# A change to a kernel

A Trainium2 kernel in Tile. Each change is traced through the code before it is run; then its result is given, and at the end why.

## The inputs

From the reference program:

~~~python
D_MODEL = 1024
BATCH = 1
SEQ = 256
DEPTH = 2
GRID_W = 64
CTX_LEN = 256
D_FF = 2816
N_SUB = 3
N_MOD = 3 * N_SUB
FFN_HALF = 0.5
NORM_EPS = 1e-6
ROPE_THETA = 10000.0
DEEP_ALPHA = (2 * DEPTH) ** 0.25
DEEP_BETA = (8 * DEPTH) ** -0.25
A_HEADS = 8
A_KV = 2
A_HD = 64
WINDOW = 128
BLOCK = 128
B_HEADS = 4
B_DK = 128
B_DV = 128
CONV_K = 5
CHUNK = 64
C_HEADS = 8
C_KV = 2
C_HD = 128
Q_BLOCK = 128
N_EVEN = (DEPTH + 1) // 2
N_ODD = DEPTH // 2
A_Q = A_HEADS * A_HD
A_KVW = A_KV * A_HD
B_QK = B_HEADS * B_DK
B_VW = B_HEADS * B_DV
B_QKV = 2 * B_QK + B_VW
AB_SIZES = (A_Q, A_KVW, A_KVW, B_QKV, B_VW, B_HEADS, B_HEADS, B_HEADS, B_HEADS)
AB_IN = A_Q + 2 * A_KVW + B_QKV + B_VW + 4 * B_HEADS
AB_OUT = A_Q + B_VW
C_IN = C_HEADS * C_HD + 2 * C_KV * C_HD
C_OUT = C_HEADS * C_HD
kernel_name = 'hybrid_dit_window_delta_axial_gqa'
_drawn_inputs = setup_inputs
def setup_inputs(seed: int = 0) -> dict:
    key = jax.random.key(seed)
    ks = jax.random.split(key, 24)
    f32 = jnp.float32
    nrm = lambda k, shape, sc: jax.random.normal(k, shape, f32) * sc
    dt = jnp.exp(jax.random.uniform(ks[13], (N_EVEN, 2, B_HEADS), f32, np.log(1e-3), np.log(1e-1)))
    return {
        'x': nrm(ks[0], (BATCH, SEQ, D_MODEL), 1.0),
        'c': nrm(ks[1], (BATCH, D_MODEL), 1.0),
        'ctx': nrm(ks[2], (BATCH, CTX_LEN, D_MODEL), 1.0),
        'c_ctx': nrm(ks[3], (D_MODEL,), 1.0),
        'ada_w': nrm(ks[4], (DEPTH, D_MODEL, N_MOD * D_MODEL), 0.5 * D_MODEL ** -0.5),
        'ada_b': nrm(ks[5], (DEPTH, N_MOD * D_MODEL), 0.02),
        'ln_g': 1.0 + nrm(ks[6], (DEPTH, N_SUB, D_MODEL), 0.02),
        'ln_b': nrm(ks[7], (DEPTH, N_SUB, D_MODEL), 0.02),
        'ffn_w_gu': nrm(ks[8], (DEPTH, 2, D_MODEL, 2 * D_FF), D_MODEL ** -0.5),
        'ffn_w_down': nrm(ks[9], (DEPTH, 2, D_FF, D_MODEL), DEEP_BETA * D_FF ** -0.5),
        'ab_w_in': nrm(ks[10], (N_EVEN, D_MODEL, AB_IN), D_MODEL ** -0.5),
        'ab_conv_w': nrm(ks[11], (N_EVEN, CONV_K, B_QKV), CONV_K ** -0.5),
        'ab_a_log': jnp.log(jax.random.uniform(ks[12], (N_EVEN, 2, B_HEADS), f32, 1.0, 16.0)),
        'ab_dt_bias': dt + jnp.log(-jnp.expm1(-dt)),
        'ab_gnorm': 1.0 + nrm(ks[14], (N_EVEN, B_DV), 0.02),
        'ab_sink': nrm(ks[15], (N_EVEN, A_HEADS), 0.5),
        'ab_w_out': nrm(ks[16], (N_EVEN, AB_OUT, D_MODEL), DEEP_BETA * AB_OUT ** -0.5),
        'c_w_in': nrm(ks[17], (N_ODD, D_MODEL, C_IN), D_MODEL ** -0.5),
        'c_q_norm': 1.0 + nrm(ks[18], (N_ODD, C_HD), 0.02),
        'c_k_norm': 1.0 + nrm(ks[19], (N_ODD, C_HD), 0.02),
        'c_w_out': nrm(ks[20], (N_ODD, C_OUT, D_MODEL), DEEP_BETA * C_OUT ** -0.5),
    }
def setup_inputs(seed=0):
    import zlib
    import numpy as np
    out = dict(_drawn_inputs(seed))
    spreads = {}
    factors = {'ctx': 5.439,
     'c_ctx': 2.86,
     'ada_b': 7.157,
     'ab_a_log': 7.827,
     'ab_dt_bias': 4.274,
     'ab_gnorm': 29.69,
     'ab_sink': 64.0,
     'c_q_norm': 25.892,
     'c_k_norm': 24.262}
    for name, (base, spread) in spreads.items():
        noise = np.random.default_rng([zlib.crc32(name.encode()), seed]).standard_normal(out[name].shape)
        drawn = base * np.exp(spread * noise) if base else spread * noise
        out[name] = __import__('jax').numpy.asarray(drawn.astype(out[name].dtype))
    for name, factor in factors.items():
        out[name] = (out[name] * factor).astype(out[name].dtype)
    return out
~~~

## The kernel

This version passes the check below. Parts that the changes do not touch are left out, as marked.

~~~python
from contextlib import ExitStack, contextmanager
import numpy as np
import concourse.bass as bass
import concourse.tile as tile
from concourse import mybir
from concourse._compat import with_exitstack
from concourse.masks import make_identity
F32 = mybir.dt.float32
F32R = mybir.dt.float32r
AF = mybir.ActivationFunctionType
ALU = mybir.AluOpType
AX = mybir.AxisListType
PSUM = bass.MemoryType.PSUM
DRAM = bass.MemoryType.DRAM
D = 1024
KD = 8
TOK = 512
LAT = 256
DFF = 2816
NFF = 22
HFF = 11
EPS = 1e-6
ALPHA = 4.0 ** 0.25
WR_BUFS = 2
CORE, EXT = 2, 4
LAT_TAGS = ("gu", "gu", "gu", "x")
class Backbone:
    def __init__(self, ctx, tc, io):
        self.ctx, self.tc, self.nc, self.io = ctx, tc, tc.nc, io
        pool = lambda name, bufs=1, **kw: ctx.enter_context(tc.tile_pool(name=name, bufs=bufs, **kw))
        self.pool = pool
        self.const = pool("const")
        self.res = pool("res")
        self.wts = pool("wts", reuse_waits="tile")
        self.dram = pool("dram", space=DRAM)
        self.chain, self.pending, self.ctx_tag, self.lnpool = None, None, "dn", None
        self.lat_tags = LAT_TAGS
    def new_ht(self):
        self.hi = self.res.tile([128, KD, TOK], F32R, tag="hthi", name="ht_hi")
        self.lo = self.res.tile([128, KD, TOK], F32R, tag="htlo", name="ht_lo")
    def phase_pool(self, name):
        return self.tc.tile_pool(name=name, bufs=1, reuse_waits="tile")
    @contextmanager
    def psum(self, **bufs):
        with self.tc.tile_pool(name="ps", bufs=1, space=PSUM, reuse_waits="tile") as self.ps:
            self.ps_bufs = bufs
            yield
    def bank(self, tag, name=None):
        return self.ps.tile([128, 512], F32, tag=tag, name=name or tag, bufs=self.ps_bufs[tag])
    def setup(self):
        nc, c, io = self.nc, self.const, self.io
        self.ident = c.tile([128, 128], F32, name="ident")
        make_identity(nc, self.ident)
        self.mhalf = c.tile([128, 16], F32, name="mhalf")
        nc.gpsimd.memset(self.mhalf, -0.5)
        self.phalf = c.tile([128, 16], F32, name="phalf")
        nc.gpsimd.memset(self.phalf, 0.5)
        self.st = c.tile([128, KD, 32], F32, name="st")
        nc.gpsimd.memset(self.st, 0.0)
        self.cols = c.tile([128, 18, KD, 2], F32, name="cols")
        self.lncol = c.tile([128, 2, 6, KD], F32, name="lncol")
        self.r = self.res.tile([128, 4, D], F32, tag="r", name="r")
        self.new_ht()
        self.gsc = self.dram.tile([6, 2, D], F32, name="gsc")
        cc = c.tile([16, 128], F32, name="cc")
# ... lines 66 to 68 left out
        pt = self.bank("x")
# ... lines 70 to 73 left out
        lg = c.tile([96, 128], F32, name="lg")
        nc.scalar.dma_start(out=lg[0:48], in_=io["ln_g"].rearrange("a b (k p) -> (a b k) p", p=128))
        nc.scalar.dma_start(out=lg[48:96], in_=io["ln_b"].rearrange("a b (k p) -> (a b k) p", p=128))
        pt = self.bank("x")
        nc.tensor.transpose(out=pt[:, 0:96], in_=lg, identity=self.ident[:96, :96])
        nc.vector.tensor_copy(out=self.lncol.rearrange("p a b k -> p (a b k)"), in_=pt[:, 0:96])
    def ada_steps(self, u, startup=False):
        nc, io = self.nc, self.io
# ... lines 82 to 84 left out
        def begin():
            br = self.adp.tile([128, 512], F32, tag="br", name="br", bufs=1)
            nc.gpsimd.memset(br, 0.0)
            for g in range(4):
                l, s = ls[g // 2]
                o = s * D + (g % 2) * 512
                nc.gpsimd.dma_start(
                    out=br[32 * g:32 * g + 2, :], in_=io["ada_b"][l, o:o + 512].partition_broadcast(2)
                )
            state["br"] = br
            state["pt"] = self.bank("x", "pada")
        def step(k):
            if k == 0:
                begin()
            if startup and k >= 2 and k < 6:
                wa = self.wts.tile([128, 2048], F32, tag="wr", name="wa", bufs=WR_BUFS)
            else:
                wa = self.adp.tile([128, 2048], F32, tag="wa", name="wa", bufs=2)
# ... lines 103 to 120 left out
        def end():
            rows = self.adp.tile([128, 512], F32, tag="rows", name="rows", bufs=1)
            nc.vector.tensor_tensor(out=rows, in0=state["pt"], in1=state["br"], op=ALU.add)
# ... lines 124 to 143 left out
    def load_gate(self, sub, lat_only=False):
        nc = self.nc
        self.gate = self.row.tile([128, 2, D], F32, tag="gate", name="gate", bufs=1)
        for j in range(1 if lat_only else 2):
            nc.gpsimd.dma_start(
                out=self.gate[:, j, :], in_=self.gsc[sub, j, :].partition_broadcast(128)
            )
    def load_ln(self, sub):
        nc, io = self.nc, self.io
        l, s = divmod(sub, 3)
        self.lnr = (self.lnpool or self.row).tile([128, 2, D], F32, tag="gate", name="lnr", bufs=1)
        for i, n in enumerate(("ln_g", "ln_b")):
            d = nc.gpsimd.dma_start(out=self.lnr[:, i, :], in_=io[n][l, s].partition_broadcast(128))
            self.after(d, [self.last_add])
    def mod_cols(self, sub):
# ... lines 159 to 161 left out
        A = self.const.tile([128, KD, 2], F32, tag="mA", name="mA", bufs=2)
        B = self.const.tile([128, KD, 2], F32, tag="mB", name="mB", bufs=2)
# ... lines 164 to 203 left out
    def h32(self):
        if self.lnpool:
            return self.sp.tile([128, 1024], F32, tag="ws", name="h32", bufs=2)[:, 0:LAT]
        return self.row.tile([128, LAT], F32, tag="h32", name="h32", bufs=3)
    def norm_tb(self, tb):
        nc = self.nc
        x = self.r[:, tb, :]
        st = self.const.tile([128, 2, 6], F32, tag="bns", name="bns", bufs=4)
        for h in range(2):
            nc.vector.bn_stats(out=st[:, h, :], in_=x[:, h * 512:(h + 1) * 512])
        mv = self.const.tile([128, 4], F32, tag="mv", name="mv", bufs=4)
# ... lines 215 to 219 left out
        )
    def affine_tb(self, tb, after):
        nc = self.nc
        x = self.r[:, tb, :]
        i = nc.gpsimd.tensor_tensor(out=x, in0=x, in1=self.lnr[:, 0, :], op=ALU.mult)
        self.after(i, [after])
        nc.gpsimd.tensor_tensor(out=x, in0=x, in1=self.lnr[:, 1, :], op=ALU.add)
    def load_w(self, src, eng=None):
        a, b = src.shape[1], src.shape[2]
        t = self.wts.tile([128, 2048], F32, tag="wr", name="wr", bufs=WR_BUFS)
        v = t[:, 0:a * b].rearrange("p (a b) -> p a b", a=a)
        (eng or self.nc.sync).dma_start(out=v, in_=src)
        return v
    def split_w(self, raw, ext=False, eng=None):
        a, b = raw.shape[1], raw.shape[2]
        nc = self.nc
        x, bufs = ("e", EXT) if ext else ("c", CORE)
        pool = self.wts
        if ext not in (True, False):
            pool, x, bufs = ext, "", 2
        hi = pool.tile([128, 1024], F32R, tag="wh" + x, name="wh", bufs=bufs)
        lo = pool.tile([128, 1024], F32R, tag="wl" + x, name="wl", bufs=bufs)
        hv = hi[:, 0:a * b].rearrange("p (a b) -> p a b", a=a)
        lv = lo[:, 0:a * b].rearrange("p (a b) -> p a b", a=a)
        nc.scalar.activation(out=hv, in_=raw, func=AF.Copy)
        (eng or nc.vector).tensor_tensor(out=lv, in0=raw, in1=hv.bitcast(F32), op=ALU.subtract)
        return hv, lv
    def link(self, inst):
        if self.chain is not None:
            if self.chain:
                self.after(inst, self.chain[-1:])
            self.chain.append(inst)
    def mm3(self, out, lhs, rhs, start, stop):
        nc = self.nc
        self.link(nc.tensor.matmul(out=out, lhsT=lhs[0], rhs=rhs[0], start=start, stop=False))
        self.link(nc.tensor.matmul(out=out, lhsT=lhs[0], rhs=rhs[1], start=False, stop=False))
        self.link(nc.tensor.matmul(out=out, lhsT=lhs[1], rhs=rhs[0], start=False, stop=stop))
    def proj(self, pt, hv, lv, rg, m=128):
        t0, t1 = rg
        for k in range(KD):
            self.mm3(
                pt[0:m, t0:t1], (hv[:, k, 0:m], lv[:, k, 0:m]),
                (self.hi[:, k, t0:t1], self.lo[:, k, t0:t1]), k == 0, k == KD - 1,
            )
    def ffn(self, sub, tail, lat_only=False, fill=()):
        nc, io, tc = self.nc, self.io, self.tc
# ... lines 266 to 268 left out
        NT = LAT if lat_only else TOK
        fill = list(fill)
        fp = self.fp
        raws = {}
        def weights(ch):
            p = ch // 2
            if p not in raws:
                raws.clear()
                raws[p] = [self.load_w(wgu[:, :, o + 256 * p:o + 256 * p + 256]) for o in (0, DFF)]
            cc = (ch % 2) * 128
            return [self.split_w(raws[p][q][:, :, cc:cc + 128], ch % 3 > 0) for q in range(2)]
        def evac(c, pts):
            sg = fp.tile([128, NT], F32, tag="sg", name="sg", bufs=2)
            nc.scalar.activation(out=sg, in_=pts[0][:, :NT], func=AF.Silu)
            nc.vector.tensor_tensor(out=sg, in0=sg, in1=pts[1][:, :NT], op=ALU.mult)
            nc.scalar.activation(out=h_hi[:, c, :], in_=sg, func=AF.Copy)
            nc.vector.tensor_tensor(out=h_lo[:, c, :], in0=sg, in1=h_hi[:, c, :].bitcast(F32), op=ALU.subtract)
            for _ in range(2):
                if fill:
                    fill.pop(0)()
        parts = ((0, 6), (6, 14), (14, 22))
        for n, (c0, c1) in enumerate(parts):
            h_hi = fp.tile([128, 8, NT], F32R, tag="hhi", name="hhi")
            h_lo = fp.tile([128, 8, NT], F32R, tag="hlo", name="hlo")
# ... lines 293 to 313 left out
    def down_weights(self, w, k0, k1, dh, plan):
        ws = []
        for a in range(k0, k1, 4):
            raw = self.load_w(w[:, a:min(a + 4, k1), dh * 512:(dh + 1) * 512])
            for b in range(a, min(a + 4, k1), 2):
                hv, lv = self.split_w(raw[:, b - a:b - a + 2, :], plan[b // 2] == "e")
                ws += [(hv[:, x, :], lv[:, x, :]) for x in range(hv.shape[1])]
        return ws
    def down_begin(self, w, h_hi, h_lo, order):
        ws = self.down_weights(w, 0, 4, 0, "cc")
        pts = [self.bank("dn", f"pdn{t}") for t in range(4)]
        for t in order:
            for kc in range(4):
                sl = slice(t * 128, (t + 1) * 128)
                self.mm3(pts[t], (h_hi[:, kc, sl], h_lo[:, kc, sl]), ws[kc], kc == 0, False)
        return pts, order
# ... lines 330 to 361 left out
    def add_y(self, pt, t, dh, mul, first):
# ... lines 363 to 365 left out
        tm = self.row.tile([128, 512], F32, tag="tm", name="tm", bufs=2)
# ... lines 367 to 375 left out
    def load_x(self):
        nc, io = self.nc, self.io
        nc.scalar.dma_start(out=self.r[:, 0:2, :], in_=io["x"][0].rearrange("(t p) d -> p t d", p=128))
        nc.scalar.dma_start(out=self.r[:, 2:4, :], in_=io["ctx"][0].rearrange("(t p) d -> p t d", p=128))
    def boundary(self, sub, streams=(0, 1), affine=(0, 1)):
        def norm(half):
            for tb in (2 * half, 2 * half + 1):
                self.norm_tb(tb)
        def rows(last):
            self.load_ln(sub)
            for j in affine:
                for tb in (2 * j, 2 * j + 1):
                    self.affine_tb(tb, last)
        def context():
            norm(1)
            rows(self.transpose_tb(1))
# ... lines 392 to 407 left out
    def start_context(self):
        f, self.pending = self.pending, None
        if f:
            f()
    def finish(self, sub, out):
        nc = self.nc
        V = nc.vector
        def tail(tb, operands):
# ... lines 416 to 420 left out
            st = self.const.tile([128, 2, 6], F32, tag="bns", name="bns", bufs=4)
            for h in range(2):
                V.bn_stats(out=st[:, h, :], in_=x[:, h * 512:(h + 1) * 512])
            mv = self.const.tile([128, 4], F32, tag="mv", name="mv", bufs=4)
# ... lines 425 to 437 left out
        return tail
    def ffn_phase(self, sub, fill=(), lat_only=False, pre=None, tail=None):
        with self.phase_pool("ada") as self.adp, self.phase_pool("ffn") as self.fp, self.phase_pool("row") as self.row, \
                self.psum(gu=3, x=1, dn=4):
            if pre:
                pre()
            self.ffn(sub, tail, lat_only, fill)
    def ab_setup(self):
        nc, io, c, P = self.nc, self.io, self.const, 128
        self.identR = c.tile([P, P], F32R, name="identR")
        nc.vector.tensor_copy(out=self.identR, in_=self.ident)
        self.maskR = c.tile([P, 2, P], F32R, name="maskR")
        self.tri = c.tile([P, 2, P], F32, name="tri")
        tmp = self.row.tile([P, 512], F32, tag="tm", name="tm", bufs=2)[:, 0:P]
# ... lines 452 to 463 left out
        self.ones = c.tile([P, P], F32, name="ones")
        nc.gpsimd.memset(self.ones, 1.0)
        self.sel = c.tile([64, 8], F32R, name="sel")
        V = nc.vector
# ... lines 468 to 470 left out
        cw = self.row.tile([P, 512], F32, tag="tm", name="tm", bufs=2)[0:60, 0:P]
        nc.scalar.dma_start(out=cw, in_=io["ab_conv_w"][0].rearrange("j (k p) -> (j k) p", p=P))
        pt = self.bank("x", "pcw")
        nc.tensor.transpose(out=pt[:, 0:60], in_=cw, identity=self.ident[:60, :60])
        self.cw = c.tile([P, 5, 12], F32, name="cwc")
        nc.vector.tensor_copy(out=self.cw.rearrange("p j k -> p (j k)"), in_=pt[:, 0:60])
        self.hd = c.tile([P, 2, 8], F32, name="hd")
        nc.gpsimd.dma_start(out=self.hd[:, 0], in_=io["ab_a_log"][0].rearrange("d h -> (d h)").partition_broadcast(P))
        nc.gpsimd.dma_start(out=self.hd[:, 1], in_=io["ab_dt_bias"][0].rearrange("d h -> (d h)").partition_broadcast(P))
        self.gn = c.tile([P, 1], F32, name="gn")
        nc.gpsimd.dma_start(out=self.gn, in_=io["ab_gnorm"][0].rearrange("(p o) -> p o", o=1))
        self.sink = c.tile([P, 8], F32, name="sink")
        nc.gpsimd.dma_start(out=self.sink, in_=io["ab_sink"][0].partition_broadcast(P))
    @contextmanager
    def temps(self, **bufs):
        with self.phase_pool("tmp") as self.tp:
            self.tp_bufs = bufs
            yield
    def tmp(self, tag):
        return self.tp.tile([128, 512], F32, tag=tag, name=tag, bufs=self.tp_bufs[tag])
    def sm(self, shape, name):
        return self.abc.tile(shape, F32, name=name)
    def ab_gates(self, w):
        nc, P = self.nc, 128
        sm = self.sm
        V = nc.vector
# ... lines 497 to 499 left out
        def project(hv, lv):
            pt = self.bank("g", "pg")
            self.proj(pt, hv, lv, (0, TOK), m=16)
            state["gf"] = self.tmp("m")[0:16, :]
            V.tensor_copy(out=state["gf"], in_=pt[0:16, :])
# ... lines 505 to 552 left out
        def rows():
            pt = self.bank("r", "pgr")
            for tb in range(4):
                nc.tensor.transpose(
                    out=pt[0:8, tb * P:(tb + 1) * P], in_=self.gc[:, tb, :], identity=self.ident
                )
            self.gr = self.tp.tile([64, 512], F32R, tag="gr", name="gr", bufs=1)
            nc.gpsimd.memset(self.gr.bitcast(F32), 0.0)
            V.tensor_copy(out=self.gr[0:8, :], in_=pt[0:8, :])
            V.tensor_tensor(
                out=self.gr[32:40, :], in0=pt[0:8, :], in1=self.gr[0:8, :].bitcast(F32), op=ALU.subtract
            )
        def exps():
            nc.scalar.activation(out=self.egl, in_=self.egl, func=AF.Exp)
            nc.scalar.activation(out=self.ekt, in_=self.ekt, func=AF.Exp)
            nc.scalar.activation(out=self.negegc, in_=self.gc, func=AF.Exp)
            V.tensor_scalar(out=self.negegc, in0=self.negegc, scalar1=-1.0, scalar2=None, op0=ALU.mult)
            V.tensor_tensor(out=self.aek, in0=self.a2, in1=self.ekt, op=ALU.mult)
        return project, scalars, sums, rows, exps
    def ab_conv(self, pt, ch, dst):
        nc = self.nc
        a = self.tmp("cacc")
        w = lambda j: self.cw[:, j, ch:ch + 1]
        nc.scalar.activation(out=a, in_=pt, func=AF.Copy, scale=w(2))
        av = a.rearrange("p (s t) -> p s t", s=2)
        pv = pt.rearrange("p (s t) -> p s t", s=2)
        for j in (0, 1, 3, 4):
            o = j - 2
            t0, t1 = max(0, -o), LAT - max(0, o)
            nc.vector.scalar_tensor_tensor(
                out=av[:, :, t0:t1], in0=pv[:, :, t0 + o:t1 + o], scalar=w(j), in1=av[:, :, t0:t1],
                op0=ALU.mult, op1=ALU.add,
            )
        nc.scalar.activation(out=dst, in_=a, func=AF.Silu)
    def ab_tok(self, src, name):
        pt = self.bank("x", name)
        for tb in range(4):
            self.nc.tensor.transpose(
                out=pt[:, tb * 128:(tb + 1) * 128], in_=src[:, tb * 128:(tb + 1) * 128], identity=self.ident
            )
        return pt
    def ab_ssq(self, pt, out):
        nc = self.nc
        sq = self.tmp("sq")
        for tb in range(4):
            sl = slice(tb * 128, (tb + 1) * 128)
            nc.scalar.activation(out=sq[:, sl], in_=pt[:, sl], func=AF.Square, accum_out=out[:, tb:tb + 1])
    def ab_pow(self, out, in_, e):
        nc = self.nc
        n = int(np.prod(in_.shape[1:]))
        ex = {-0.5: self.mhalf, 0.5: self.phalf}[e]
        nc.gpsimd.tensor_tensor(out=out, in0=in_, in1=ex[:, 0:n].rearrange("p (t h) -> p t h", h=in_.shape[2]), op=ALU.pow)
    def ab_proj(self):
        nc, io, P = self.nc, self.io, 128
        V = nc.vector
        w = io["ab_w_in"][0].rearrange("(k p) f -> p k f", p=P)
        L = self.long
        self.skT = skT = L.tile([P, 4, TOK], F32, name="skT")
        self.sqT = sqT = L.tile([P, 2, 4, TOK], F32, name="sqT")
        self.skt = skt = L.tile([P, 4, 4, P], F32, name="skt")
# ... lines 613 to 619 left out
        jobs += [(2304 + P * h, 0) for h in range(4)] + [(1792 + P * h, 0) for h in range(4)]
        ws, raws = [], {}
        def need(n):
            while len(ws) <= min(n, len(jobs) - 1):
                c0, ext = jobs[len(ws)]
                if c0 == 2816:
                    ws.append(self.split_w(self.load_w(w[:, :, c0:c0 + 16]), True))
                    continue
                p = c0 - (c0 % 256)
                if p not in raws:
                    raws.clear()
                    raws[p] = self.load_w(w[:, :, p:p + 256])
                eng = nc.gpsimd if c0 < 1280 or c0 >= 1792 and c0 < 2304 else None
                ws.append(self.split_w(raws[p][:, :, c0 - p:c0 - p + P], bool(ext), eng))
            return ws[min(n, len(jobs) - 1)]
        def chunk(n, tag="pm"):
            need(n + 1)
            pt = self.bank(tag, "pproj")
            self.proj(pt, *ws[n], (0, TOK))
            return pt
        def k_tok(h):
            pk = self.ab_tok(skT[:, h, :], "pkt")
            nc.scalar.activation(out=skt[:, :, h, :], in_=pk.rearrange("p (t x) -> p t x", t=4), func=AF.Copy)
            self.ab_ssq(pk, ssk[:, :, h])
        def q_tok(h):
            self.ab_ssq(self.ab_tok(sqT[:, 0, h, :], "pqt"), ssq[:, :, h])
        project, scalars, sums, rows, exps = self.ab_gates(w)
        self.rope = self.abc.tile([P, 2, 2, 32], F32, name="ropea")
        nc.gpsimd.dma_start(out=self.rope, in_=io["rope_a"].rearrange("(t p) c f -> p t c f", p=P))
        need(3)
        pts = []
        for n in range(4):
            pts.append(self.bank("r" if n > 1 else "pm", "pproj"))
            self.proj(pts[n], *ws[n], (0, LAT))
        self.start_context()
        nc.gpsimd.dma_start(out=self.xs, in_=self.r)
        for n in range(4):
            need(4 + n // 2)
            self.proj(pts[n], *ws[n], (LAT, TOK))
            self.ab_conv(pts[n], 4 + n, skT[:, n, :])
            if n:
                k_tok(n - 1)
        self.vt = vt = L.tile([P, 4, 4, P], F32, tag="gate", name="vt", bufs=1)
        project(*need(4))
        scalars()
        k_tok(3)
        V.tensor_scalar(out=ssk, in0=ssk, scalar1=EPS, scalar2=None, op0=ALU.add)
        self.ab_pow(rk, ssk, -0.5)
        self.ab_pow(rki, ssk, 0.5)
        for h in range(4):
            pt = chunk(5 + h, "pm" if h else "q")
            self.ab_conv(pt, h, sqT[:, 0, h, :])
            if h:
                q_tok(h - 1)
# ... lines 674 to 682 left out
                rows()
        for h in range(4):
            pt = chunk(9 + h)
            zt = self.tmp("m")
            nc.scalar.activation(out=zt, in_=pt, func=AF.Copy)
            nc.sync.dma_start(out=self.zscr[h], in_=zt)
            if h == 0:
                q_tok(3)
# ... lines 691 to 693 left out
        self.ab_pow(self.rq, ssq, -0.5)
        V.tensor_scalar(out=self.rq, in0=self.rq, scalar1=float(P) ** -0.5, scalar2=None, op0=ALU.mult)
        self.ab_solve_begin()
        vTs = []
        def v_tok(h):
            pv = self.ab_tok(vTs[h], "pvt")
            V.tensor_tensor(
                out=vt[:, :, h, :], in0=pv.rearrange("p (t x) -> p t x", t=4),
                in1=rki[:, :, h].unsqueeze(2).to_broadcast([P, 4, P]), op=ALU.mult,
            )
        for h in range(4):
            pt = chunk(13 + h)
            vTs.append(self.tmp("vT"))
            self.ab_conv(pt, 8 + h, vTs[h])
            zt = self.tmp("m")
            nc.sync.dma_start(out=zt, in_=self.zscr[h])
            nc.scalar.activation(out=zt, in_=zt, func=AF.Silu)
            nc.sync.dma_start(out=self.zscr[h], in_=zt)
            if h:
                v_tok(h - 1)
        return lambda: v_tok(3)
    def ab_gram(self, h):
        nc, P = self.nc, 128
        V = nc.vector
        skT, sqT = self.skT, self.sqT
        atp = self.wts.tile([P, 2, 4, P], F32R, tag="whe", name="AT", bufs=EXT).bitcast(F32)
        ptp = self.wts.tile([P, 2, 4, P], F32R, tag="wle", name="PT", bufs=EXT).bitcast(F32)
# ... lines 721 to 723 left out
        for tb in range(4):
            sl = slice(tb * P, (tb + 1) * P)
            nc.tensor.matmul(out=pG[:, sl], lhsT=skT[:, h, sl], rhs=skT[:, h, sl], start=True, stop=True)
            nc.tensor.matmul(out=pQ[:, sl], lhsT=skT[:, h, sl], rhs=sqT[:, 0, h, sl], start=True, stop=True)
# ... lines 728 to 736 left out
        for d in (1, 0):
            u = 4 * d + h
            pr = prs[1 - d]
            nc.tensor.matmul(
                out=pr.rearrange("p (t x) -> p t x", t=4), lhsT=self.identR,
                rhs=self.maskR[:, d].unsqueeze(1).to_broadcast([P, 4, P]),
                start=False, stop=True, skip_group_check=True,
            )
            E = self.tmp("E")
            E3 = E.rearrange("p (t x) -> p t x", t=4)
            for tb in range(4):
                nc.scalar.activation(
                    out=E3[:, tb, :], in_=pr[:, tb * P:(tb + 1) * P], func=AF.Exp, bias=self.neggc[:, tb, u:u + 1]
                )
            for tb in range(4):
# ... lines 752 to 761 left out
            for b in range(4):
                s32 = slice(32 * b, 32 * b + 32)
                nc.sync.dma_start(
                    out=self.scr_out[u, :, b].rearrange("t j i -> j t i"), in_=src[s32, :, s32]
                )
                nc.gpsimd.memset(self.AT[u][s32, :, s32], 0.0)
    def ab_solve_begin(self):
        nc, P = self.nc, 128
        W = self.sp.tile([P, 32, 32], F32, tag="ws", name="W", bufs=2)
        X = self.sp.tile([P, 32, 32], F32, tag="ws", name="X", bufs=2)
        nc.gpsimd.memset(X, 0.0)
        nc.gpsimd.memset(X.rearrange("p a b -> p (a b)")[:, ::33], 1.0)
        nc.sync.dma_start(out=W.rearrange("p a b -> p (a b)"), in_=self.scr_out.rearrange("u t b j i -> (u t b) (j i)"))
        self.W, self.X, self.solved = W, X, 0
    def ab_solve(self, n):
        nc, P = self.nc, 128
        V, W, X = nc.vector, self.W, self.X
        for j in range(self.solved, min(self.solved + n, 31)):
            m, k = j + 1, 31 - j
            pv = self.aw.tile([P, 256], F32, tag="prd", name="prd", bufs=1)[:, 0:m * k].rearrange("p (a b) -> p a b", a=m)
            V.tensor_tensor(
                out=pv, in0=X[:, 0:m, j:j + 1].to_broadcast([P, m, k]),
                in1=W[:, j:j + 1, j + 1:32].to_broadcast([P, m, k]), op=ALU.mult,
            )
            V.tensor_tensor(out=X[:, 0:m, j + 1:32], in0=X[:, 0:m, j + 1:32], in1=pv, op=ALU.subtract)
            self.solved = j + 1
            if j == 30:
                nc.sync.dma_start(
                    out=self.scr_in.rearrange("u t b j i -> (u t b) (j i)"), in_=X.rearrange("p a b -> p (a b)")
                )
    def ab_attn_proj(self, last):
        nc, io, P = self.nc, self.io, 128
        V = nc.vector
        w = io["ab_w_in"][0].rearrange("(k p) f -> p k f", p=P)
        ar = self.res.tile([P, 8, TOK], F32, tag="r", name="ar")
        self.qT, self.kz = ar[:, 0:4], ar[:, 4:8]
        self.va_tok = self.abc.tile([P, 4, 2, 64], F32, name="va_tok")
        rope = self.rope
        for v in range(4):
            z = slice(64, P) if v % 2 == 0 else slice(0, 64)
            nc.gpsimd.memset(self.kz[z, v, :], 0.0)
        tmp = lambda: self.aw.tile([P, 512], F32, tag="m", name="m", bufs=3)
        def rot(dst, src, tb, n):
            if tb >= 2:
                nc.scalar.activation(out=dst, in_=src, func=AF.Copy)
                return
            co, si = (rope[:, tb, i, :].unsqueeze(1).to_broadcast([P, n, 32]) for i in range(2))
            t = tmp()
            t1 = t[:, 0:32 * n].rearrange("p (h x) -> p h x", h=n)
            t2 = t[:, 256:256 + 32 * n].rearrange("p (h x) -> p h x", h=n)
            x1, x2 = src[:, :, 0:32], src[:, :, 32:64]
            V.tensor_tensor(out=t1, in0=x1, in1=co, op=ALU.mult)
            V.tensor_tensor(out=t2, in0=x2, in1=si, op=ALU.mult)
            V.tensor_tensor(out=dst[:, :, 0:32], in0=t1, in1=t2, op=ALU.subtract)
            V.tensor_tensor(out=t1, in0=x1, in1=si, op=ALU.mult)
            V.tensor_tensor(out=t2, in0=x2, in1=co, op=ALU.mult)
            V.tensor_tensor(out=dst[:, :, 32:64], in0=t1, in1=t2, op=ALU.add)
        def weights(p):
            raw = self.load_w(w[:, :, 256 * p:256 * p + 256])
            return [self.split_w(raw[:, 4 * x:4 * x + 4, :], self.aw if p == 0 else False) for x in range(2)]
        order = (2, 0, 1)
        ws = {2: weights(2)}
        done = [last]
        for n, p in enumerate(order):
            for tb in range(4):
                sl = slice(tb * P, (tb + 1) * P)
                if tb == 1 and n < 2:
                    ws[order[n + 1]] = weights(order[n + 1])
                pt = self.bank("pm", "pat")
                for k in range(KD):
                    hv, lv = ws[p][k // 4]
                    self.mm3(
                        pt[:, 0:256], (self.hi[:, k, sl], self.lo[:, k, sl]),
                        (hv[:, k % 4, :], lv[:, k % 4, :]), k == 0, k == KD - 1,
                    )
                if p < 2:
                    q = tmp()[:, 0:256]
                    rot(q.rearrange("p (h x) -> p h x", h=4), pt[:, 0:256].rearrange("p (h x) -> p h x", h=4), tb, 4)
                    def finish(p=p, sl=sl, q=q):
                        pq = self.bank("x", "pqT")
                        for c in range(2):
                            nc.tensor.transpose(
                                out=pq[:, c * P:(c + 1) * P], in_=q[:, c * P:(c + 1) * P], identity=self.ident
                            )
                        nc.scalar.activation(
                            out=self.qT[:, 2 * p:2 * p + 2, sl], in_=pq[:, 0:256].rearrange("p (c x) -> p c x", c=2),
                            func=AF.Copy,
                        )
                else:
                    nc.scalar.activation(
                        out=self.va_tok[:, tb].rearrange("p a b -> p (a b)"), in_=pt[:, P:2 * P], func=AF.Copy
                    )
                    t = tmp()[:, 0:P]
                    rot(t.rearrange("p (h x) -> p h x", h=2), pt[:, 0:P].rearrange("p (h x) -> p h x", h=2), tb, 2)
                    def finish(sl=sl, t=t):
                        pk = self.bank("x", "pkT")
                        nc.tensor.transpose(out=pk[:, 0:P], in_=t, identity=self.ident)
                        for v in range(4):
                            src = slice(64 * (v // 2), 64 * (v // 2) + 64)
                            dst = slice(64 * (v % 2), 64 * (v % 2) + 64)
                            if v % 3:
                                nc.scalar.activation(out=self.kz[dst, v, sl], in_=pk[src, 0:P], func=AF.Copy)
                            else:
                                V.tensor_copy(out=self.kz[dst, v, sl], in_=pk[src, 0:P])
                done.pop()()
                done.append(finish)
                self.ab_solve(3)
        self.ab_solve(31)
        done.pop()()
    def split_o(self, c, sl, src):
        nc = self.nc
        nc.scalar.activation(out=self.hi[:, c, sl], in_=src, func=AF.Copy)
        nc.vector.tensor_tensor(
            out=self.lo[:, c, sl], in0=src, in1=self.hi[:, c, sl].bitcast(F32), op=ALU.subtract
        )
    def attn_a(self):
        nc, P = self.nc, 128
        V = nc.vector
        items = [(tb, h) for tb in (2, 3, 0, 1) for h in range(8)]
        state = {}
        def scores(tb, h):
            sl = slice(tb * P, (tb + 1) * P)
            k0 = 0 if tb < 2 else LAT
            nk = TOK - k0
            s = self.bank("dn", "pS")[:, 0:nk]
            nc.tensor.matmul(
                out=s, lhsT=self.qT[:, h // 2, sl], rhs=self.kz[:, 2 * (h // 4) + h % 2, k0:TOK], start=True, stop=True
            )
            if tb < 2:
                m0 = P * (1 - tb)
                nc.tensor.matmul(
                    out=s[:, m0:m0 + P], lhsT=self.identR, rhs=self.maskR[:, 1 - tb],
                    start=False, stop=True, skip_group_check=True,
                )
            st = self.abc.tile([P, 8], F32, tag="ast", name="ast", bufs=6)
# ... lines 897 to 908 left out
        def turn(tb, h):
            pe, nb, b0 = state[tb, h]
            pP = self.bank("dn", "pP")
            for b in range(nb):
                nc.tensor.transpose(out=pP[:, b * P:(b + 1) * P], in_=pe[:, b * P:(b + 1) * P], identity=self.ident)
            pT = self.tmp("pT")[:, 0:nb * P]
            if h % 2:
                nc.scalar.activation(out=pT, in_=pP[:, 0:nb * P], func=AF.Copy)
            else:
                V.tensor_copy(out=pT, in_=pP[:, 0:nb * P])
            state[tb, h] = (pT, nb, b0)
        def values(tb, h):
# ... lines 921 to 925 left out
            for b in range(nb):
                nc.tensor.matmul(
                    out=pO[64 * half:64 * half + 64, 0:P], lhsT=self.va_tok[:, b0 + b, kv, :],
                    rhs=pT[:, b * P:(b + 1) * P], start=(b == 0), stop=(b == nb - 1),
                    tile_position=(0, 64 * half),
                )
            if half:
                self.split_o(h // 2, slice(tb * P, (tb + 1) * P), pO[:, 0:P])
        def slot(i):
            if i < 32:
                scores(*items[i])
            if 0 <= i - 2 < 32:
                turn(*items[i - 2])
            if 0 <= i - 3 < 32:
                values(*items[i - 3])
        return [lambda i=i: slot(i) for i in range(35)]
    def delta_inverse(self):
        nc, P = self.nc, 128
        V = nc.vector
        flat = lambda t: t.rearrange("p t x -> p (t x)")
        cube = lambda t: t.rearrange("p (t x) -> p t x", t=4)
        self.xv = self.tp.tile([P, 4, 512], F32, name="xv")
        nc.gpsimd.memset(self.xv, 0.0)
        state = {}
        units = [4 * d + h for h in range(4) for d in range(2)]
        def load(n):
            u = units[n]
            a = cube(self.xv[:, n % 4])
            for b in range(4):
                s32 = slice(32 * b, 32 * b + 32)
                (nc.sync if b % 2 else nc.gpsimd).dma_start(
                    out=a[s32, :, s32], in_=self.scr_in[u, :, b].rearrange("t j i -> j t i")
                )
        def begin(n):
# ... lines 960 to 970 left out
            N = self.tmp("va")
            nc.scalar.activation(out=N, in_=pN, func=AF.Copy)
            state[n] = (xT, N, xT)
        def step(n, it):
            xT, N, Z = state[n]
            pZ = self.bank("sc", "pZ")
            for tb in range(4):
                nc.tensor.matmul(
                    out=pZ[:, tb * P:(tb + 1) * P], lhsT=N[:, tb * P:(tb + 1) * P], rhs=Z[:, tb, :],
                    start=True, stop=True,
                )
            Zn = self.AT[units[n]] if it == 2 else cube(self.tmp("o"))
            V.tensor_tensor(out=Zn, in0=xT, in1=cube(pZ), op=ALU.subtract)
            state[n] = (xT, N, Zn)
# ... lines 985 to 995 left out
    def delta_scan(self):
        nc, P = self.nc, 128
        V = nc.vector
        hs = lambda t, h: t[:, h * P:(h + 1) * P]
        order = ((2, 3, 0, 1), (3, 2, 1, 0))
        S, Sd = [None, None], [None, None]
        pO, cnt = {}, {}
        zero = self.abc.tile([P, P], F32R, name="zeroR")
        V.tensor_scalar(out=zero, in0=self.ident, scalar1=0.0, scalar2=None, op0=ALU.mult)
# ... lines 1005 to 1037 left out
        def update(s, d):
# ... lines 1039 to 1041 left out
            if s < 3:
# ... lines 1043 to 1045 left out
                if s == 0:
                    Sd[d] = self.sp.tile([P, 2, TOK], F32, tag="ws", name=f"S{d}", bufs=2)
# ... lines 1048 to 1064 left out
            for h in range(4):
                if s:
                    nc.tensor.matmul(
                        out=hs(pO[tb], h), lhsT=self.sqT[:, d, h, sl], rhs=hs(So, h),
                        start=False, stop=True, skip_group_check=True,
                    )
                nc.tensor.matmul(
                    out=hs(pO[tb], h), lhsT=self.PT[4 * d + h][:, tb, :], rhs=hs(va[d], h),
                    start=False, stop=True, skip_group_check=True,
                )
            cnt[tb] += 1
        jobs, outs = [], {}
        for s in range(4):
            for f in (keys, solve, update):
                for d in range(2):
                    if f is not keys or s:
                        jobs.append(lambda f=f, s=s, d=d: f(s, d))
                    else:
                        f(s, d)
            if s % 2:
                for d in range(2):
                    tb = order[d][s]
                    outs[tb] = {}
                    jobs.append(lambda tb=tb: self.delta_norm(tb, pO.pop(tb), outs[tb]))
                if s == 1:
                    late = [lambda tb=order[d][s]: self.delta_out(tb, outs[tb]) for d in range(2)]
                else:
                    end = [lambda tb=order[d][s]: self.delta_out(tb, outs[tb]) for d in range(2)]
            if s == 2:
                jobs[-2:-2] = late
        return jobs, end
    def delta_norm(self, tb, pO, state):
        nc, P = self.nc, 128
        V = nc.vector
# ... lines 1099 to 1101 left out
        st = self.abc.tile([P, 3, 4], F32, tag="dst", name="dst", bufs=2)
        V.tensor_reduce(out=st[:, 0], in_=sq.rearrange("p (h x) -> p h x", h=4), axis=AX.X, op=ALU.add)
        rq = self.rq[:, tb, :]
        V.tensor_tensor(out=st[:, 1], in0=rq, in1=rq, op=ALU.mult)
        V.tensor_tensor(out=st[:, 0], in0=st[:, 0], in1=st[:, 1], op=ALU.mult)
        V.tensor_scalar(out=st[:, 0], in0=st[:, 0], scalar1=1.0 / P, scalar2=EPS, op0=ALU.mult, op1=ALU.add)
        nc.gpsimd.tensor_tensor(out=st[:, 1], in0=st[:, 0], in1=self.mhalf[:, 0:4], op=ALU.pow)
        V.tensor_tensor(out=st[:, 2], in0=st[:, 1], in1=rq, op=ALU.mult)
# ... lines 1110 to 1114 left out
    def delta_out(self, tb, state):
        nc, P = self.nc, 128
        V = nc.vector
        sl = slice(tb * P, (tb + 1) * P)
        z = self.tmp("z")
        i = nc.sync.dma_start(
            out=z.rearrange("p (h x) -> p h x", h=4), in_=self.zscr[:, :, sl].rearrange("h p x -> p h x")
        )
        self.after(i, [state["i"]])
        pt = self.bank("sc", "pOT")
        for h in range(4):
            nc.tensor.transpose(out=pt[:, h * P:(h + 1) * P], in_=state["o"][:, h * P:(h + 1) * P], identity=self.ident)
        V.scalar_tensor_tensor(out=z, in0=pt, scalar=self.gn, in1=z, op0=ALU.mult, op1=ALU.mult)
        z3 = z.rearrange("p (h x) -> p h x", h=4)
        nc.scalar.activation(out=self.hi[:, 4:8, sl], in_=z3, func=AF.Copy)
        V.tensor_tensor(out=self.lo[:, 4:8, sl], in0=z3, in1=self.hi[:, 4:8, sl].bitcast(F32), op=ALU.subtract)
    def ab_phase(self, sub=1):
        tc, nc, io = self.tc, self.nc, self.io
        P = 128
        self.xs = self.dram.tile([P, 4, D], F32, name="xs")
        self.scr_out = self.dram.tile([8, 4, 4, 32, 32], F32, name="scr_out")
        self.scr_in = self.dram.tile([8, 4, 4, 32, 32], F32, name="scr_in")
        self.zscr = self.dram.tile([4, P, TOK], F32, name="zscr")
        wo = io["ab_w_out"][0].rearrange("(k p) f -> p k f", p=P)
        with ExitStack() as st:
            with self.phase_pool("abl") as self.long, self.phase_pool("abc") as self.abc, \
                    self.phase_pool("abs") as self.sp:
                with self.psum(pm=2, x=2, g=1, q=1, r=2):
                    self.ctx_tag, self.lnpool = "x", self.long
                    with self.temps(cacc=2, sq=2, vT=2, E=2, sT=1, m=2):
                        last = self.ab_proj()
                        self.ctx_tag, self.lnpool = "dn", None
                        last()
                    with self.phase_pool("aw") as self.aw:
                        self.ab_attn_proj(lambda: None)
                self.new_ht()
                st.enter_context(self.psum(O=2, sc=2, dn=4))
                with self.temps(z=2, va=2, o=3, pexp=3, pT=2):
                    att = self.attn_a()
                    inv = self.delta_inverse()
                    for i, f in enumerate(inv):
                        f()
                        if i % 2 and att:
                            att.pop(0)()
                    jobs, end = self.delta_scan()
                    n, m = len(att), len(jobs)
                    for i, f in enumerate(jobs):
                        f()
                        while att and (n - len(att)) * m < (i + 1) * n:
                            att.pop(0)()
                    for f in att:
# ... lines 1166 to 1169 left out
            with self.phase_pool("aor") as self.row:
                self.r = self.res.tile([P, 4, D], F32, tag="r", name="r")
# ... lines 1172 to 1176 left out
    def after(self, inst, others):
        ins = inst.ins
        for o in others:
            self.tc.add_manual_dep(
                ins, o.ins.name,
                mybir.DependencyInfo(mybir.DependencyClass.NoSync, mybir.DependencyReason.DATA),
                reason="activation table order",
            )
    def mixer_c(self):
        nc, io, P = self.nc, self.io, 128
        V = nc.vector
        w = io["c_w_in"][0].rearrange("(k p) f -> p k f", p=P)
        L = self.long
        qT = L.tile([P, 8, LAT], F32, name="qT")
        kT = L.tile([P, 2, TOK], F32, name="kT")
        vt = L.tile([P, 4, 2, P], F32, name="vtok")
        gam = L.tile([P, 2, P], F32, name="gam")
        nc.gpsimd.dma_start(out=gam[:, 0], in_=io["c_q_norm"][0].partition_broadcast(P))
        nc.gpsimd.dma_start(out=gam[:, 1], in_=io["c_k_norm"][0].partition_broadcast(P))
        rope = L.tile([P, 2, 2, 64], F32, name="ropec")
        nc.gpsimd.dma_start(out=rope, in_=io["rope_c"].rearrange("(t p) c f -> p t c f", p=P))
        def norm_rot(pt, tb, which):
            p3 = pt[:, 0:256].rearrange("p (h x) -> p h x", h=2)
            st = L.tile([P, 3, 2], F32, tag="cst", name="cst", bufs=4)
# ... lines 1201 to 1212 left out
            ov = o.rearrange("p (h x) -> p h x", h=2)
            co, si = (rope[:, tb, i, :].unsqueeze(1).to_broadcast([P, 2, 64]) for i in range(2))
            t = self.tmp("ct")
            t1, t2, t3, t4 = (t[:, 128 * i:128 * i + 128].rearrange("p (h x) -> p h x", h=2) for i in range(4))
# ... lines 1217 to 1225 left out
        for p in (0, 1, 2, 3, 4, 5):
            if p == 2:
                self.start_context()
            ntb = 2 if p < 4 else 4
            raw = self.load_w(w[:, :, 256 * p:256 * p + 256])
            ws = [self.split_w(raw[:, 4 * x:4 * x + 4, :], p % 3 > 0) for x in range(2)]
            pts = []
            for tb in range(ntb):
                sl = slice(tb * P, (tb + 1) * P)
                pts.append(self.bank("pm", "pct"))
                for k in range(KD):
# ... lines 1237 to 1255 left out
        for h in range(8):
            kv = h // 4
            for tb in range(2):
# ... lines 1259 to 1261 left out
                st = L.tile([P, 4], F32, tag="cst2", name="cst2", bufs=4)
# ... lines 1263 to 1279 left out
    def c_phase(self, sub=4):
        tc, io = self.tc, self.io
        with self.phase_pool("cl") as self.long, self.phase_pool("cr") as self.row, \
                self.temps(csq=2, cx=3, ct=2, cpe=3, cpT=3), self.psum(pm=2, x=1, s=2, p=2, o=1):
            self.mixer_c()
        with self.phase_pool("cor") as self.row, \
                self.psum(gu=3, x=1, dn=4):
            self.load_gate(sub, True)
            self.down(
                io["c_w_out"][0].rearrange("(k p) f -> p k f", p=128), self.hi, self.lo, 1.0, True, 2,
                self.boundary(sub, (0,), (0,)), ("ccee", "eeee"),
            )
# ... lines 1292 to 1294 left out
    def pre():
        b.setup()
        b.load_x()
        for f in ada(0, True):
            f()
        b.mod_cols(0)
        for j in (0, 1):
            b.transpose_tb(j)
# ... lines 1303 to 1308 left out
INS = [
# ... lines 1310 to 1312 left out
def rope_table(head_dim):
    n = head_dim // 4
    inv = np.float32(10000.0) ** (-np.arange(n, dtype=np.float32) / np.float32(n))
    t = np.arange(LAT)
    ang = np.concatenate(
        [(t // 64).astype(np.float32)[:, None] * inv, (t % 64).astype(np.float32)[:, None] * inv], axis=-1
    )
    return np.stack([np.cos(ang), np.sin(ang)], axis=1).astype(np.float32)
def kernel(**inputs):
# ... lines 1322 to 1324 left out
    arrays, io = {}, {}
# ... lines 1326 to 1328 left out
    for name, a in data.items():
        arrays[f"in_{name}_dram"] = a
        io[name] = nc.dram_tensor(f"in_{name}_dram", a.shape, mybir.dt.from_np(a.dtype), kind="ExternalInput").ap()
    out = nc.dram_tensor("out_0_dram", (1, LAT, D), F32, kind="ExternalOutput").ap()
# ... lines 1333 to 1337 left out
~~~

## The check

Each version is built for the chip and then run in the instruction-level simulator with its race detector on. The run must end, and the outputs must be finite and agree with the reference within bounds. A version can fail by a data race, a semaphore race, a deadlock, NaN or inf, wrong values, a read of memory that it has not written, or a refusal by the build. The simulator fills memory that was never written with NaN and refuses most reads of bytes that still belong to an earlier tile. Tile gives a tile its slot at its first write; tiles of one tag take their slots in the order in which the code first writes them, while other ready work may be reordered; a deadlock over slots is found when the kernel is built.

## Change 1, to the kernel above

~~~diff
--- before.py
+++ after.py
@@ -583,7 +583,7 @@
                 out=av[:, :, t0:t1], in0=pv[:, :, t0 + o:t1 + o], scalar=w(j), in1=av[:, :, t0:t1],
                 op0=ALU.mult, op1=ALU.add,
             )
-        nc.scalar.activation(out=dst, in_=a, func=AF.Silu)
+        return nc.scalar.activation(out=dst, in_=a, func=AF.Silu)
     def ab_tok(self, src, name):
         pt = self.bank("x", name)
         for tb in range(4):
@@ -629,7 +629,7 @@
                 if p not in raws:
                     raws.clear()
                     raws[p] = self.load_w(w[:, :, p:p + 256])
-                eng = nc.gpsimd if c0 < 1280 or c0 >= 1792 and c0 < 2304 else None
+                eng = nc.gpsimd if c0 < 1280 else None
                 ws.append(self.split_w(raws[p][:, :, c0 - p:c0 - p + P], bool(ext), eng))
             return ws[min(n, len(jobs) - 1)]
         def chunk(n, tag="pm"):
@@ -694,6 +694,8 @@
         self.ab_pow(self.rq, ssq, -0.5)
         V.tensor_scalar(out=self.rq, in0=self.rq, scalar1=float(P) ** -0.5, scalar2=None, op0=ALU.mult)
         self.ab_solve_begin()
+        self.ab_attn_begin()
+        self.ab_attn_proj((2,), None, lambda: self.tmp("m"))
         vTs = []
         def v_tok(h):
             pv = self.ab_tok(vTs[h], "pvt")
@@ -704,10 +706,12 @@
         for h in range(4):
             pt = chunk(13 + h)
             vTs.append(self.tmp("vT"))
-            self.ab_conv(pt, 8 + h, vTs[h])
+            i = self.ab_conv(pt, 8 + h, vTs[h])
+            self.after(i, [self.last_exp])
             zt = self.tmp("m")
             nc.sync.dma_start(out=zt, in_=self.zscr[h])
-            nc.scalar.activation(out=zt, in_=zt, func=AF.Silu)
+            i = nc.scalar.activation(out=zt, in_=zt, func=AF.Silu)
+            self.after(i, [self.last_exp])
             nc.sync.dma_start(out=self.zscr[h], in_=zt)
             if h:
                 v_tok(h - 1)
@@ -745,7 +749,7 @@
             E = self.tmp("E")
             E3 = E.rearrange("p (t x) -> p t x", t=4)
             for tb in range(4):
-                nc.scalar.activation(
+                self.last_exp = nc.scalar.activation(
                     out=E3[:, tb, :], in_=pr[:, tb * P:(tb + 1) * P], func=AF.Exp, bias=self.neggc[:, tb, u:u + 1]
                 )
             for tb in range(4):
@@ -789,18 +793,19 @@
                 nc.sync.dma_start(
                     out=self.scr_in.rearrange("u t b j i -> (u t b) (j i)"), in_=X.rearrange("p a b -> p (a b)")
                 )
-    def ab_attn_proj(self, last):
+    def ab_attn_begin(self):
+        nc, P = self.nc, 128
+        ar = self.res.tile([P, 8, TOK], F32, tag="r", name="ar")
+        self.qT, self.kz = ar[:, 0:4], ar[:, 4:8]
+        self.va_tok = self.abc.tile([P, 4, 2, 64], F32, name="va_tok")
+        for v in range(4):
+            z = slice(64, P) if v % 2 == 0 else slice(0, 64)
+            nc.gpsimd.memset(self.kz[z, v, :], 0.0)
+    def ab_attn_proj(self, order, pool, tmp):
         nc, io, P = self.nc, self.io, 128
         V = nc.vector
         w = io["ab_w_in"][0].rearrange("(k p) f -> p k f", p=P)
-        ar = self.res.tile([P, 8, TOK], F32, tag="r", name="ar")
-        self.qT, self.kz = ar[:, 0:4], ar[:, 4:8]
-        self.va_tok = self.abc.tile([P, 4, 2, 64], F32, name="va_tok")
         rope = self.rope
-        for v in range(4):
-            z = slice(64, P) if v % 2 == 0 else slice(0, 64)
-            nc.gpsimd.memset(self.kz[z, v, :], 0.0)
-        tmp = lambda: self.aw.tile([P, 512], F32, tag="m", name="m", bufs=3)
         def rot(dst, src, tb, n):
             if tb >= 2:
                 nc.scalar.activation(out=dst, in_=src, func=AF.Copy)
@@ -818,14 +823,13 @@
             V.tensor_tensor(out=dst[:, :, 32:64], in0=t1, in1=t2, op=ALU.add)
         def weights(p):
             raw = self.load_w(w[:, :, 256 * p:256 * p + 256])
-            return [self.split_w(raw[:, 4 * x:4 * x + 4, :], self.aw if p == 0 else False) for x in range(2)]
-        order = (2, 0, 1)
-        ws = {2: weights(2)}
-        done = [last]
+            return [self.split_w(raw[:, 4 * x:4 * x + 4, :], pool if p == 0 else False) for x in range(2)]
+        ws = {order[0]: weights(order[0])}
+        done = [lambda: None]
         for n, p in enumerate(order):
             for tb in range(4):
                 sl = slice(tb * P, (tb + 1) * P)
-                if tb == 1 and n < 2:
+                if tb == 1 and n + 1 < len(order):
                     ws[order[n + 1]] = weights(order[n + 1])
                 pt = self.bank("pm", "pat")
                 for k in range(KD):
@@ -865,8 +869,8 @@
                                 V.tensor_copy(out=self.kz[dst, v, sl], in_=pk[src, 0:P])
                 done.pop()()
                 done.append(finish)
-                self.ab_solve(3)
-        self.ab_solve(31)
+                if p < 2:
+                    self.ab_solve(4)
         done.pop()()
     def split_o(self, c, sl, src):
         nc = self.nc
@@ -1146,7 +1150,9 @@
                         self.ctx_tag, self.lnpool = "dn", None
                         last()
                     with self.phase_pool("aw") as self.aw:
-                        self.ab_attn_proj(lambda: None)
+                        self.ab_attn_proj(
+                            (0, 1), self.aw, lambda: self.aw.tile([P, 512], F32, tag="m", name="m", bufs=3)
+                        )
                 self.new_ht()
                 st.enter_context(self.psum(O=2, sc=2, dn=4))
                 with self.temps(z=2, va=2, o=3, pexp=3, pT=2):
~~~

### Trace

1. Diff in order.
 - `ab_conv` returns its final Silu instruction.
 - The `eng` choice drops columns 1792 to 2303, so the v-head low halves are subtracted on Vector instead of GpSimd.
 - After `ab_solve_begin()`, `ab_attn_begin()` and `ab_attn_proj((2,), None, ...)` are now called inside `ab_proj`. They touch `res` tag "r", `abc` `va_tok`, `wts` tags "wr", "whc", "wlc", PSUM tags "pm" and "x", and temp tag "m".
 - The conv Silu and z Silu get NoSync edges from `self.last_exp`.
 - `ab_gram` records `last_exp`.
 - The set-up of `ar`, `kz` and `va_tok` moves to `ab_attn_begin`, and `ab_attn_proj` takes `order`, `pool` and `tmp`.
 - The prefetch test becomes `n + 1 < len(order)`. `ab_solve(4)` runs only for p < 2 and the closing `ab_solve(31)` is gone.
 - The "aw" phase calls the projection with `(0, 1)`.

2. Engine change. The v-head split becomes `nc.vector.tensor_tensor(out=lv, in0=raw, in1=hv.bitcast(F32), op=ALU.subtract)`. Both inputs and the output are SBUF tiles starting at partition 0. That is a legal Vector operation, and the two inputs share a start quadrant. Closed.

3. Does `last_exp` exist before its first read? It is assigned inside `ab_gram`, whose calls fall in omitted lines. `ab_solve_begin` reads `scr_out`, which `ab_gram` writes, so the calls should precede it. The printed text shows no call, so this rests on that inference. The edges join ScalarE instructions to an earlier ScalarE instruction and point forward in code order, so they form no loop themselves.

4. Solve steps. `ab_solve` needs j = 0 to 30, 31 steps. The second call visits p = 0 and p = 1, four blocks each, 8 × 4 = 32 ≥ 31. After seven calls j = 0..27 are done; the eighth does 28, 29, 30 and issues the `scr_in` store at `j == 30`. The p = 2 call never touches `self.aw` through `ab_solve`, so the pool's absence there is harmless. Closed by `min(self.solved + n, 31)`.

5. Tag "r". `ar` replaces the residual in its slot. The save `nc.gpsimd.dma_start(out=self.xs, in_=self.r)` and the pending context work started by `start_context()` are both issued before `ab_attn_begin()`. The slot is released only after all accessors of the old tile, so `ar`'s first memset waits for them. The later call in "aw" reuses `self.qT`; the zero halves of `self.kz` were written in `ab_attn_begin`. Each `kz` half is memset on one partition range and copied on the other. Closed.

6. Temp tag "m", now two slots instead of three. For tb = 0, `rot` writes its inner tile first, then the outer `t`. For tb = 1 the inner tile takes the freed slot, and outer 1 needs the slot of outer 0. Outer 0 is read by `finish` for tb = 0, called after that `rot`. Does it block? The transpose reads only outer 0 and a new "x" bank, neither of which depends on outer 1. It is ready work and may be issued earlier, after which the slot frees. No cycle from this tag alone.

7. Weight tags. `weights(2)` calls `self.split_w(raw[:, 4 * x:4 * x + 4, :], pool if p == 0 else False)` for x = 0 and 1. With False, `x, bufs = ("e", EXT) if ext else ("c", CORE)` selects "whc" and "wlc", two slots each. Which tiles occupy them at this point? The z and v jobs are `(2304 + P * h, 0)` and `(1792 + P * h, 0)`, all with ext 0. The uses `chunk(9 + h)` and `chunk(13 + h)` with `8 + h` place z at 9 to 12 and v at 13 to 16.
 - `chunk(9)` calls `need(10)`, a middle trip `chunk(11)` calls `need(12)`, and the last z trip `chunk(12)` calls `need(13)`.
 - So before the new call, `ws[12]` and `ws[13]` have been written into the two "whc" slots.
 - `ws[12]` is released after `chunk(12)`'s matmuls. `ws[13]` is read only by `self.proj(pt, *ws[n], (0, TOK))` in `chunk(13)`, which follows the new call in code.
 - The attention tile x = 0 takes the slot of `ws[12]`. Tile x = 1 must have the slot of `ws[13]`.

8. Can `chunk(13)` be issued early, as `finish` could in step 6? Its output is `self.bank("pm", "pproj")`, and the phase has `pm=2`. The new projection's four `self.bank("pm", "pat")` tiles are earlier tiles of the same tag, so they must be first written before `chunk(13)`'s bank.
 - pat 0 can take a bank and run k = 0..3 with x = 0; k = 4..7 reads `ws[p][1]`, the missing tile.
 - pat 1 can likewise take the other bank and stops at k = 4.
 - pat 2 needs a bank from pat 0, which is not complete and not read out. pat 3 stands behind it.
 - `chunk(13)`'s bank stands behind pat 3.

9. The loop closes. Tile x = 1 waits for the release of `ws[13]`; that release waits for `chunk(13)`; `chunk(13)` waits for pat 2 and 3 to get and give up "pm" banks; those wait for pat 0 and 1, which wait for tile x = 1. The same holds for "wlc". Reordering ready work does not open it, since every edge is a slot or a data dependence.

10. Could the earlier placement have avoided it? There, all of chunks 13 to 16 preceded `weights(2)`, and `need(n + 1)` is capped at `len(jobs) - 1`, so no prefetched but unconsumed v weight remained. The new place sits between the prefetch of `ws[13]` and its use. The omitted lines before `ab_solve_begin()` cannot remove the later printed reader of `ws[13]`.

11. Other tags. "wr" has two slots: the pair loaded for 1792 stays live until `ws[14]` is split, and the attention raw takes the other slot. `rope` is loaded before use. Neither adds an earlier failure.

12. Forecast. The slot cycle over "whc"/"wlc" and "pm" is met on every schedule and while the kernel is built, before any simulated value or race. The doubt left is in the unprinted job-list head, which the index uses nevertheless pin down. A deadlock is expected.

Verdict before the run: it deadlocks (chance of passing: 4 in 100).

### Result

The version deadlocked.

~~~text
DeadlockException: Deadlock detected!
Tile r_6204 (needed by I-6205, InstDMACopy from kernel.py::1178) is waiting for a slot of tag 'r' (without tag= or offset=, a tile's tag is its name) of pool 'res' (bufs=1); all of that tag's slots are held by ar_4019.
Tile wr_4224 (needed by I-4225, InstDMACopy from kernel.py::231) is waiting for a slot of tag 'wr' (without tag= or offset=, a tile's tag is its name) of pool 'wts' (bufs=2); all of that tag's slots are held by wr_3916, wr_4025.
Tile wh_4031 (needed by I-4033, InstActivation from kernel.py::244) is waiting for a slot of tag 'whc' of pool 'wts' (bufs=2); all of that tag's slots are held by wh_3918, wh_4027.
Tile pat_4109 (needed by I-4110, InstMatmult from kernel.py::254) is waiting for a slot of tag 'pm' of pool 'ps' (bufs=2); all of that tag's slots are held by pat_4035, pat_4069.
If the tiles on a line above must be live at the same time, raise bufs= for their tag or give some of them another tag.
  line 1339, in kernel: with tile.TileContext(nc, schedule_with_timeline_sim=True) as tc, ExitStack() as ctx:
~~~

## Why change 1 failed

Another version passed the same check. Against the failing version (the hunks that bear on the fault; one other is left out):

~~~diff
--- before.py
+++ after.py
@@ -633,7 +633,7 @@
                 ws.append(self.split_w(raws[p][:, :, c0 - p:c0 - p + P], bool(ext), eng))
             return ws[min(n, len(jobs) - 1)]
         def chunk(n, tag="pm"):
-            need(n + 1)
+            need(n + (n != 12))
             pt = self.bank(tag, "pproj")
             self.proj(pt, *ws[n], (0, TOK))
             return pt
@@ -683,6 +683,8 @@
                 rows()
         for h in range(4):
             pt = chunk(9 + h)
+            if h == 3:
+                wkv = self.ab_attn_weights(2)
             zt = self.tmp("m")
             nc.scalar.activation(out=zt, in_=pt, func=AF.Copy)
             nc.sync.dma_start(out=self.zscr[h], in_=zt)
@@ -695,7 +697,7 @@
         V.tensor_scalar(out=self.rq, in0=self.rq, scalar1=float(P) ** -0.5, scalar2=None, op0=ALU.mult)
         self.ab_solve_begin()
         self.ab_attn_begin()
-        self.ab_attn_proj((2,), None, lambda: self.tmp("m"))
+        self.ab_attn_proj((2,), {2: wkv}, None, lambda: self.tmp("m"), lambda: need(13))
         vTs = []
         def v_tok(h):
             pv = self.ab_tok(vTs[h], "pvt")
@@ -801,10 +803,13 @@
         for v in range(4):
             z = slice(64, P) if v % 2 == 0 else slice(0, 64)
             nc.gpsimd.memset(self.kz[z, v, :], 0.0)
-    def ab_attn_proj(self, order, pool, tmp):
+    def ab_attn_weights(self, p, pool=False):
+        w = self.io["ab_w_in"][0].rearrange("(k p) f -> p k f", p=128)
+        raw = self.load_w(w[:, :, 256 * p:256 * p + 256])
+        return [self.split_w(raw[:, 4 * x:4 * x + 4, :], pool if p == 0 else False) for x in range(2)]
+    def ab_attn_proj(self, order, ws, pool, tmp, then=lambda: None):
         nc, io, P = self.nc, self.io, 128
         V = nc.vector
-        w = io["ab_w_in"][0].rearrange("(k p) f -> p k f", p=P)
         rope = self.rope
         def rot(dst, src, tb, n):
             if tb >= 2:
@@ -821,16 +826,14 @@
             V.tensor_tensor(out=t1, in0=x1, in1=si, op=ALU.mult)
             V.tensor_tensor(out=t2, in0=x2, in1=co, op=ALU.mult)
             V.tensor_tensor(out=dst[:, :, 32:64], in0=t1, in1=t2, op=ALU.add)
-        def weights(p):
-            raw = self.load_w(w[:, :, 256 * p:256 * p + 256])
-            return [self.split_w(raw[:, 4 * x:4 * x + 4, :], pool if p == 0 else False) for x in range(2)]
-        ws = {order[0]: weights(order[0])}
         done = [lambda: None]
         for n, p in enumerate(order):
             for tb in range(4):
                 sl = slice(tb * P, (tb + 1) * P)
                 if tb == 1 and n + 1 < len(order):
-                    ws[order[n + 1]] = weights(order[n + 1])
+                    ws[order[n + 1]] = self.ab_attn_weights(order[n + 1], pool)
+                if tb == 3:
+                    then()
                 pt = self.bank("pm", "pat")
                 for k in range(KD):
                     hv, lv = ws[p][k // 4]
~~~

`chunk(12)` calls `need(n + 1)`, so `ws[13]` is split into a "whc" slot (likely `wh_3918`) that only `chunk(13)` reads. The moved projection stands between them. Its x = 0 half takes the slot `ws[12]` gives up (`wh_4027`); x = 1 (`wh_4031`) finds both slots held. `pat_4035` and `pat_4069` need x = 1 for k = 4..7, so neither "pm" bank is freed and `pat_4109` waits. `chunk(13)` would free `wh_3918`, but its "pm" bank comes after the fourth pat. The cycle is closed. The "wr" and "r" lines follow from it: `wr_3916`, likely the 1792 pair, still has `ws[14]` to be split, and `wr_4025` waits on x = 1.

The deciding rule, stated by the check, is that tiles of one tag are first written in code order; slot counts come from `CORE, EXT = 2, 4` and `pm=2`.

The repair cures it. `need(n + (n != 12))` leaves out the prefetch. `wkv = self.ab_attn_weights(2)` after `chunk(12)`'s matmuls takes the slots of `ws[11]` and `ws[12]`. `then()` at `tb == 3` runs `need(13)`, whose slot is freed by the fourth pat's matmuls, which do not need `ws[13]`.

On a chip. The build stops while the instructions are being ordered, so no program exists and nothing reaches a chip.

The trace in hindsight. The forecast was right. Step 7 found the unread `ws[13]` in one of two "whc" slots, and steps 8 and 9 closed the cycle through "pm"; the message shows the same holders, with the third pat waiting. Recounted: z is `chunk(9)` to `chunk(12)`, v is `chunk(13)` to `chunk(16)`, and eight calls of `ab_solve(4)` cover the 31 steps. Step 3's order of `ab_gram` rested on left-out lines; the passing version keeps those edges, so they raise no fault there. Step 7's reliance on the unprinted head of the job list is settled by the message. Step 11 described the "wr" holders correctly.

To carry over. When a block that allocates from a rotating tag is moved between a prefetch and its use, list which prefetched tiles are still unread at the new place. Then check whether their readers must first pass a second tag, here the PSUM banks, that the moved block holds.
